# A change to a kernel

A Trainium2 kernel in Tile. Each change is traced through the code before it is run; then its result is given, and at the end why.

## The inputs

From the reference program:

~~~python
D_MODEL = 1024
BATCH = 1
SEQ = 1024
DEPTH = 1
CHUNK = 64
D_MIX = D_MODEL
GDN_HEADS = 4
GDN_HEAD_DIM = 128
GDN_WIDTH = GDN_HEADS * GDN_HEAD_DIM
SC_WIDTH = D_MIX - GDN_WIDTH
SC_GROUPS = 8
GDN_CONV = 4
SC_CONV = 3
D_FF = -(-8 * D_MODEL // (3 * 256)) * 256
RMS_EPS = 1e-6
L2_EPS = 1e-6
Q_OFF = 0
K_OFF = GDN_WIDTH
V_OFF = 2 * GDN_WIDTH
Z_OFF = 3 * GDN_WIDTH
A_OFF = 4 * GDN_WIDTH
BETA_OFF = A_OFF + GDN_HEADS
SCB_OFF = BETA_OFF + GDN_HEADS
SCC_OFF = SCB_OFF + SC_WIDTH
SCH_OFF = SCC_OFF + SC_WIDTH
D_IN = SCH_OFF + SC_WIDTH
kernel_name = "hybrid_gdn_shortconv_adaln_block"
_drawn_inputs = setup_inputs
def setup_inputs(seed: int = 0) -> dict:
    key = jax.random.key(seed)
    ks = jax.random.split(key, 20)
    f32 = jnp.float32
    nrm = lambda k, shape, scale: jax.random.normal(k, shape, f32) * scale
    dt = jnp.exp(jax.random.uniform(ks[8], (DEPTH, GDN_HEADS), f32, math.log(1e-3), math.log(1e-1)))
    return {
        "x": nrm(ks[0], (BATCH, SEQ, D_MODEL), 1.0),
        "c": nrm(ks[1], (BATCH, D_MODEL), 1.0),
        "w_ada": nrm(ks[2], (DEPTH, D_MODEL, 6 * D_MODEL), 0.5 * D_MODEL ** -0.5),
        "b_ada": nrm(ks[3], (DEPTH, 6 * D_MODEL), 0.02),
        "norm1_w": 1.0 + nrm(ks[4], (DEPTH, D_MODEL), 0.02),
        "w_in": nrm(ks[5], (DEPTH, D_MODEL, D_IN), D_MODEL ** -0.5),
        "conv_qkv_w": nrm(ks[6], (DEPTH, GDN_CONV, 3 * GDN_WIDTH), GDN_CONV ** -0.5),
        "A_log": jnp.log(jax.random.uniform(ks[7], (DEPTH, GDN_HEADS), f32, 1.0, 16.0)),
        "dt_bias": dt + jnp.log(-jnp.expm1(-dt)),
        "gdn_norm_w": 1.0 + nrm(ks[9], (DEPTH, GDN_HEAD_DIM), 0.02),
        "conv_short_w": nrm(ks[10], (DEPTH, SC_CONV, SC_WIDTH), SC_CONV ** -0.5),
        "w_out": nrm(ks[11], (DEPTH, D_MIX, D_MODEL), D_MIX ** -0.5),
        "norm2_w": 1.0 + nrm(ks[12], (DEPTH, D_MODEL), 0.02),
        "w_gate": nrm(ks[13], (DEPTH, D_MODEL, D_FF), D_MODEL ** -0.5),
        "w_up": nrm(ks[14], (DEPTH, D_MODEL, D_FF), D_MODEL ** -0.5),
        "w_down": nrm(ks[15], (DEPTH, D_FF, D_MODEL), D_FF ** -0.5),
        "norm_f_w": 1.0 + nrm(ks[16], (D_MODEL,), 0.02),
    }
def setup_inputs(seed=0):
    import zlib
    import numpy as np
    out = dict(_drawn_inputs(seed))
    spreads = {}
    factors = {'norm1_w': 5.691, 'gdn_norm_w': 64.0, 'norm2_w': 53.549, 'norm_f_w': 8.744}
    for name, (base, spread) in spreads.items():
        noise = np.random.default_rng([zlib.crc32(name.encode()), seed]).standard_normal(out[name].shape)
        drawn = base * np.exp(spread * noise) if base else spread * noise
        out[name] = __import__('jax').numpy.asarray(drawn.astype(out[name].dtype))
    for name, factor in factors.items():
        out[name] = (out[name] * factor).astype(out[name].dtype)
    return out
~~~

## The kernel

This version passes the check below. Parts that the changes do not touch are left out, as marked.

~~~python
import threading
from contextlib import ExitStack
import concourse.bass as bass
import concourse.tile as tile
from concourse import mybir
from concourse.masks import make_identity
from concourse._compat import with_exitstack
F32 = mybir.dt.float32
F32R = mybir.dt.float32r
BF16 = mybir.dt.bfloat16
AF = mybir.ActivationFunctionType
ALU = mybir.AluOpType
PSUM = bass.MemoryType.PSUM
DRAM = bass.MemoryType.DRAM
P = 128
HEAT = (4, 12, 16)
DMA_T = (1.8, 0.9)
D = 1024
KB = 8
NT = 8
HT = 512
NF = 22
EPS = 1e-6
MT_Q, MT_K, MT_V = 0, 4, 8
Z_COL = 1536
AB_COL = 2048
SCB_COL = 2056
SCC_COL = 2568
SCH_COL = 3080
RAW = 5
N_FLIGHT = 2
T_START = (8.6, 10.5, 11.1, 2.9, 2.9)
PIPE0 = 8.25
AHEAD_T = 0.5
HOLD = dict(pe=0.0, dve=0.12, act=0.12, sp=0.0, pool=0.0)
# ... lines 36 to 42 stand in the diff
STEPSD = STEPS[:4] + (STEPS[5], STEPS[4], STEPS[6])
A_IX = {n: i for i, n in enumerate(("A11", "A12", "S2", "S1", "S4", "S3", "A22"))}
B_IX = {n: i for i, n in enumerate(("T1", "T2", "T3", "T4", "B11", "B21", "B22"))}
@with_exitstack
def kernel_body(
    ctx: ExitStack,
    tc: tile.TileContext,
    x: bass.AP,
    x_t: bass.AP,
    c_cols: bass.AP,
    cols: bass.AP,
    w_mod: bass.AP,
    w_in0: bass.AP,
    w_in: bass.AP,
    w_ab: bass.AP,
    A_log: bass.AP,
    dt_bias: bass.AP,
    w_out: bass.AP,
    w_gate: bass.AP,
    w_up: bass.AP,
    w_down: bass.AP,
    norm_f_w: bass.AP,
    consts: bass.AP,
    out: bass.AP,
):
    nc = tc.nc
# ... lines 69 to 84 left out
    PE, DVE, ACT, POOL, SP = (Ordered(n, e) for n, e in (
        ("pe", nc.tensor), ("dve", nc.vector), ("act", nc.scalar), ("pool", nc.gpsimd), ("sp", nc.sync)))
# ... lines 87 to 92 left out
    def nm(s):
        n_id[0] += 1
        return f"{s}_{n_id[0]}"
# ... lines 96 to 98 left out
    cst = ctx.enter_context(tc.tile_pool(name="cst", bufs=1))
    hp_ = ctx.enter_context(tc.tile_pool(name="hp", bufs=1))
    wst = ctx.enter_context(tc.tile_pool(name="wst", bufs=1))
# ... lines 102 to 120 left out
    x2_scr = drp.tile([NT, P, D], F32, name="x2_scr", tag="x2_scr")
# ... lines 122 to 174 left out
    def split(raw, hi, lo, eng, hi_eng=ACT):
        cpy(hi_eng, hi, raw)
        eng.tensor_tensor(lo, raw, hi.bitcast(F32), ALU.subtract)
# ... lines 178 to 205 left out
    for i in range(2):
        dg = raw_t([P, 4, P])
        seq("dve", DVE.tensor_tensor(dg, bc1(ident, 4), bc2(c_act[:, 4 * i:4 * i + 4], P), ALU.mult))
        c_ps.append(misc.get())
# ... lines 210 to 217 left out
    def norm_rs(t, pool, tag, rs):
        junk = pool.tile([P, D], BF16, name=nm("jk"), tag="junk", bufs=1)
        st = pool.tile([P, 2], F32, name=nm("st"), tag=tag, bufs=4)
        ACT.activation(junk, t, AF.Square, scale=1.0 / 32.0, accum_out=st[:, 0:1])
        POOL.tensor_scalar(st[:, 1:2], st[:, 0:1], EPS, None, ALU.add)
        rsqrt_pow(rs, st[:, 1:2], 1)
# ... lines 224 to 227 left out
    seq("act", ACT.activation(warm, nhalf[:, 0:1], AF.Sqrt, scale=-1.0))
    for i, t in enumerate(x0):
        rs, s0, s1 = rs0[:, i:i + 1], st0[:, 2 * i:2 * i + 1], st0[:, 2 * i + 1:2 * i + 2]
        junk = sp.tile([P, D], BF16, name=nm("jk"), tag="junk", bufs=1)
        seq("act", ACT.activation(junk, t, AF.Square, scale=1.0 / 32.0, accum_out=s0))
        seq("act", ACT.activation(s1, s0, AF.Sqrt, bias=eps_c))
        seq("dve", DVE.reciprocal(rs, s1))
        if i < 2:
            seq("dve", DVE.tensor_scalar(t, t, rs, None, ALU.mult))
        elif i == 2:
            seq("dve", DVE.scalar_tensor_tensor(nb1, bac[:, 8:16], 1.0, n1c, ALU.add, ALU.mult))
            seq("dve", DVE.tensor_scalar(dgx[i], ident, rs, None, ALU.mult))
        else:
            seq("act", ACT.activation(dgx[i], ident, AF.Copy, scale=rs))
# ... lines 242 to 247 left out
        def tile(self, pool, shape, dtype, name, need=()):
            if self.sim.cur is not None:
                self.sim.request(["slot", self, need])
            t0, i = self.slots.pop(0)
            t = pool.tile(list(shape), dtype, name=nm(name), tag=f"{self.tag}{i}", bufs=1)
            self.sim.own(t, self, i, t0)
            return t
        def take(self, ids):
            self.slots = [s for s in self.slots if s[1] not in ids]
    class Sim:
# ... lines 258 to 271 left out
        def free(self, t):
            res, i = self.owner.pop(t.tensor.name)
            res.slots.append((max([a[4] for a in self.acc.get(t.tensor.name, [])] + [0.0]), i))
            res.slots.sort()
        def spawn(self, fn, prio, *args):
# ... lines 277 to 287 left out
            self.tasks.append(task)
# ... lines 289 to 293 left out
        def wait(self, cond):
            if not cond():
                self.request(["wait", cond])
        def region(self, ap):
            name = ap.tensor.name
            dims = [list(d) for d in ap.ap]
            if ap.space == bass.MemoryType.DRAM:
                whole = not ("y_scr" in name or "z_scr" in name)
                rs = D
            else:
                whole, rs = False, dims[0][0]
            if whole or rs == 0:
# ... lines 306 to 314 left out
        def cost(self, eng, op, a, k):
            outs, ins = [], []
            pos = [v for v in a if hasattr(v, "tensor")]
            if "out" in k:
                outs.append(k["out"])
            else:
                outs.append(pos.pop(0))
            ins += pos
            for n, v in k.items():
                if n != "out" and hasattr(v, "tensor"):
                    (outs if n == "accum_out" else ins).append(v)
# ... lines 326 to 335 left out
            elif op == "dma_start":
                busy, lat = 0.44, None
            elif eng == "act":
                big = max([n] + [v.free_size() for v in ins])
                busy = 0.15 + (0.1 if hasattr(k.get("scale"), "tensor") else 0.0) + big * 0.0007 + (0.19 if "accum_out" in k else 0.0)
                lat = busy + 0.25
                func = [v for v in a if isinstance(v, type(AF.Silu)) and v in (AF.Silu, AF.Exp, AF.Ln)] if op == "activation" else []
                if func:
                    table = str(func[0]).split(".")[-1]
            elif eng == "pool":
                busy = 1.1 if op == "tensor_tensor" else 0.1 + n * 0.0009 if op == "memset" else 0.65 if n >= 256 else 0.5
                lat = busy + 0.15
            else:
                big = max([n] + [v.free_size() for v in ins])
                sb = all(v.space != PSUM for v in outs + ins)
                if op == "memset":
                    busy = 0.08 + n * 0.0005
                elif sb and op in ("tensor_copy", "tensor_scalar"):
# ... lines 354 to 356 left out
                if "accum_out" in k:
# ... lines 358 to 371 left out
        def record(self, eng, outs, ins, end, read_end):
            for w, aps in ((False, ins), (True, outs)):
                for ap in aps:
# ... lines 375 to 378 left out
                    elif not w:
                        l[:] = [a for a in l if a[5] or not (a[6] == eng and p0 <= a[0] and a[1] <= p1 and f0 <= a[2] and a[3] <= f1)]
                    l.append([p0, p1, f0, f1, end if w else read_end, w, eng])
# ... lines 382 to 405 left out
        def resume(self, task):
# ... lines 407 to 413 left out
            elif r[0] == "error":
# ... lines 415 to 427 left out
        def run(self):
            while True:
                self.settle()
                best, cand = None, []
                for task in self.tasks:
# ... lines 433 to 438 left out
                    cand.append((prio(task), t, task["n"], r[1][r[2]], task))
# ... lines 440 to 460 left out
                self.idle.setdefault(eng, []).append((self.t[eng], t, busy, task["name"], "", outs[0].tensor.name))
# ... lines 462 to 478 left out
    sim = Sim(seq, dict(pe=T_START[0], dve=T_START[1], act=T_START[2], pool=T_START[3], sp=T_START[4]))
    mover[0] = sim
    sim.pipe = PIPE0
    for t, at in [(x0[0], 8.9), (x0[1], 9.8), (x0[2], 7.4), (x0[3], 8.4), (dgx[2], 10.2), (dgx[3], 11.1), (rs0, 10.7)] + [(cols_a, 5.0), (nb1, 9.7), (c_act, 4.0), (c_bc, 7.2)]:
        sim.acc[t.tensor.name] = [[0, P, 0, 1 << 30, at, True, None]]
# ... lines 484 to 501 left out
    def escale(dst, src, col):
        sim.either([("act", "activation", nc.scalar.activation, (dst, src, AF.Copy), dict(scale=col)),
# ... lines 504 to 514 left out
    done = set()
# ... lines 516 to 527 left out
    def sums0():
        cb = c_bc.rearrange("p a b c -> p (a b c)")
        for k in range(KB):
# ... lines 531 to 533 left out
            for s_, col in ((1, s1c), (0, b1c)):
                r = mods[:, 2 * k + s_:2 * k + s_ + 1]
                DVE.scalar_tensor_tensor(t[:, s_], t[:, s_], 1.0, cb, ALU.mult, ALU.mult, accum_out=r)
                if s_:
                    ACT.activation(s1c[:, k:k + 1], r, AF.Identity, bias=nb1[:, k:k + 1], scale=n1c[:, k:k + 1])
                else:
                    ACT.activation(b1c[:, k:k + 1], r, AF.Identity, bias=bac[:, k:k + 1])
# ... lines 541 to 543 left out
    def late_scale():
        sim.wait(lambda: 0 in h_hi)
        for i in (2, 3):
            ACT.activation(x0[i], x0[i], AF.Copy, scale=rs0[:, i:i + 1])
# ... lines 548 to 566 left out
    def h_make(k, h, ps, first=None):
        hf = hfs.tile(sp, [P, HT], F32, "hf")
        ACT.activation(h[:, 0, :], ps, AF.Identity, bias=b1c[:, k:k + 1], scale=s1c[:, k:k + 1])
        if first is not None:
            first[k] = h
        if first is not None:
            ACT.activation(hf, ps, AF.Identity, bias=b1c[:, k:k + 1], scale=s1c[:, k:k + 1])
        else:
            sim.either([("act", "activation", nc.scalar.activation, (hf, ps, AF.Identity), dict(bias=b1c[:, k:k + 1], scale=s1c[:, k:k + 1])),
# ... lines 576 to 646 left out
    def ab_phase(hf):
        sim.wait(lambda: "wab" in done and H[KB - 1][0] is not None and (hf == 0 or "h1" in done))
        ps = bank(chb, "ab")
# ... lines 650 to 678 left out
        ACT.activation(eb, ab[:, :, 4:8], AF.Exp, scale=-1.0)
# ... lines 680 to 686 left out
        DVE.reciprocal(rd, den)
        beta = sm("beta", cst, 2)
        DVE.tensor_scalar(eb, eb, 1.0, None, ALU.add)
        DVE.reciprocal(beta, eb)
# ... lines 691 to 719 left out
    def h1_load():
        sim.wait(lambda: "loads0" in done)
        for j in range(4):
            t = xp.tile([P, 2, HT], F32, name=nm("xt"), tag="x", bufs=8)
            dma(t, x_t[2 * j:2 * j + 2, :, HT:D].rearrange("k p c -> p k c"))
            x1t.append(t)
# ... lines 726 to 732 left out
    def h1_work():
        sim.wait(lambda: "x1" in done)
        while h1_left:
            k = h1_left.pop(0)
            h = h_slot(k, 1)
            hf = hfs.tile(sp, [P, HT], F32, "hf")
            DVE.scalar_tensor_tensor(hf, x1t[k // 2][:, k % 2], s1c[:, k:k + 1], RS, ALU.mult, ALU.mult)
            ACT.activation(h[:, 0, :], hf, AF.Identity, bias=b1c[:, k:k + 1])
# ... lines 741 to 743 left out
            if all(H[j][1] is not None for j in range(KB)):
# ... lines 745 to 748 left out
    def ev_c(i):
        def ev(ps, hf):
            t = prs.tile(b1p, [P, 515], F32, "ch")
# ... lines 752 to 807 left out
    todo = [(n[0], int(n[1]), (0, 1) if n[2] == "2" else (int(n[2]),)) for n in TASKS]
# ... lines 809 to 811 left out
    def loader():
        sim.wait(lambda: "loads0" in done)
        while todo:
            sim.wait(lambda: any(may(kd_, hv_) for kd_, _, hv_ in todo))
            kind, i, halves = todo.pop(next(n for n, (kd_, _, hv_) in enumerate(todo) if may(kd_, hv_)))
            for c0, hs, evac, start in tiles_of(kind, i, halves):
# ... lines 818 to 820 left out
                items.append(it)
                for n in range(2):
# ... lines 823 to 826 left out
                    sim.spawn(split_unit, lambda: PR["hurry"] if ready_u[0] < 2 else PR["split"], it, n, r)
# ... lines 828 to 870 left out
    def ev_o(ps, m):
# ... lines 872 to 875 left out
        if not sq_acc:
            sq_acc.append(wst.tile([P, HT], F32, name=nm("sq"), tag="aacc", bufs=1))
            ACT.activation(sq_acc[0], x_, AF.Square, scale=1.0 / 32.0)
            return
        r = raw()
        ACT.activation(r, x_, AF.Square, scale=1.0 / 32.0)
# ... lines 882 to 884 left out
    def ada():
# ... lines 886 to 888 left out
        for b in range(4):
            for m in range(KB):
                for ch in range(2):
                    cs = slice(ch * HT, (ch + 1) * HT)
                    r = raw()
                    dma(r, w_mod[m, :, b + 2, cs])
                    DVE.scalar_tensor_tensor(r, r, 1.0, cb[:, cs], ALU.mult, ALU.mult, accum_out=msum[:, ch, 8 * b + m:8 * b + m + 1])
# ... lines 896 to 901 left out
            elif b == 1:
# ... lines 903 to 905 left out
            elif b == 2:
# ... lines 907 to 913 left out
    heads = range(4)
    def decays(hf, h, dec):
        st = sc_[hf]
# ... lines 917 to 923 left out
        for t in range(4):
            ACT.activation(L[:, t, :], L[:, t, :], AF.Exp, bias=st["G"][:, t, h:h + 1], scale=-1.0)
        for t in range(4):
            ACT.activation(at[:, t, :], at[:, t, :], AF.Exp, bias=st["nG"][:, t, h:h + 1])
        DVE.tensor_copy(egl, qd[:, :, P - 1])
        dec[h] = dict(at=at, L=L, WQ=WQ, egl=egl)
    def stage_a(hf, h, dl, T, dec):
        st = sc_[hf]
        sim.wait(lambda: all((x, h, hf) in done for x in "kq") and h in dec)
        qk = qkT[h, hf]
        kv_, qv = qk[:, 0, :], qk[:, 1, :]
        hcol = lambda n: st[n][:, :, h]
# ... lines 936 to 942 left out
        junk = gt("jk", (P, P), BF16)
        for t in range(4):
            ACT.activation(junk, pk[:, tsl(t)], AF.Square, accum_out=ss[:, 0, t:t + 1])
        for t in range(4):
            escale(kt[:, t, :], pk[:, tsl(t)], st["kd"][:, t, h:h + 1])
# ... lines 948 to 954 left out
        DVE.reciprocal(av, nk)
# ... lines 956 to 988 left out
        for t in range(4):
            ACT.activation(junk, pq[:, tsl(t)], AF.Square, accum_out=ss[:, 1, t:t + 1])
        free(pq)
        free(junk)
# ... lines 993 to 1007 left out
            escale(us[hf][:, h, t, :], pv[:, tsl(t)], bv[:, t:t + 1])
        free(pv)
        free(bv)
        done.add(("vt", hf, h))
    Q_AT = {(0, 0): 32, (1, 0): 96, (0, 1): 0, (1, 1): 64}
    def merge(hf, h, T, XA, DD):
        t_ = T[h]
        L = t_["L"]
        sim.wait(lambda: ("a", hf, h) in done)
        pP = bank(chb, "P")
        for g in range(2):
            mm(v3(pP[:, 32 * g:32 * g + P], 4), L[:, 2 * g + 1, :], bc1(DD[:, 1, 2 * h + g, :], 4))
        ecopy(DD[:, 0, 2 * h:2 * h + 2, :], v3(pP[:, 0:64], 2))
        free(pP)
        Tt = t_["Tt"] = gt("Tt")
        X = xbd[0][:, 4 * h:4 * h + 4, :]
        DVE.transpose(flat(Tt), flat(X))
        ecopy(X[64:128, 0:4:2, 64:128], X[0:64, 1:4:2, 0:64])
        pQ = bank(chb, "Q")
        for g in range(2):
            mm(v3(pQ[:, 32 * g:32 * g + P], 4), XA[:, 2 * h + g, :], bc1(DD[:, 0, 2 * h + g, :], 4))
        for p in (1, 0):
            q = Q_AT[p, 1]
            ecopy(Tt[64:96, p:4:2, 96:128], v3(pQ[q:q + 32, 0:64], 2))
        ecopy(Tt[0:64, 0:4:2, 64:128], Tt[64:128, 1:4:2, 64:128])
        for p in range(2):
            q = Q_AT[p, 0]
# ... lines 1035 to 1041 stand in the diff
        free(L)
        PP = gt("PP", (P, P))
        ecopy(PP, pP[:, 0:P])
        free(pP)
        pQ = bank(chb, "Q")
        for g in range(2):
            mm(v3(pQ[:, 64 * g:64 * g + P], 2), X[:, 2 * g, :], bc1(PP[:, 64 * g:64 * g + 64], 2))
        free(PP)
        for p in range(2):
            ecopy(Tt[0:64, p:4:2, 64:128], v3(pQ[64 * p:64 * p + 64, 0:P], 2))
        free(pQ)
        if hf == 0:
            for q in (32, 96):
                POOL.memset(X[q:q + 32, 0:4:2, q - 32:q], 0.0)
        sim.wait(lambda: ("vt", hf, h) in done)
        done.add(("uw", hf, h))
    def turned(A, tmp):
        for n, to in enumerate((tmp, gp.tile([64, 512], F32, name="turn", tag="turn", bufs=1))):
            DVE.transpose(v3(to, 16), A[:, :, 16 * n:16 * n + 16].rearrange("p a b -> p b a"))
            for r in (1, 3, 0, 2):
                q = r // 2 * 32
                cpy(ACT if r % 2 else POOL, xbd[0][32 * r:32 * r + 32, :, 32 * r + 16 * n:32 * r + 16 * n + 16],
                    to[q:q + 32, :].rearrange("p (b t) -> p t b", b=16)[:, r % 2 * 16:r % 2 * 16 + 16, :])
    def gdn(hf):
        sim.wait(lambda: hf in sc_ and "gp" in done and (hf == 0 or ("chain", 0) in done))
        st = sc_[hf]
# ... lines 1068 to 1070 left out
        for h in heads:
# ... lines 1072 to 1076 left out
        sim.wait(lambda: all(("L", hf, h) in done for h in heads))
        A = gt("A", (64, 32, 32))
        tmp = gt("qs", (64, 512))
        dma(flat(A), dl)
        DVE.memset(flat(A)[:, 0:1024:33], 1.0)
        for j in range(1, 31):
            n = 31 - j
            tv = tmp[:, 0:n * j].rearrange("p (a b) -> p a b", a=n)
            DVE.tensor_tensor(tv, bc2(A[:, j + 1:32, j], j), bc1(A[:, j, 0:j], n), ALU.mult)
            DVE.tensor_tensor(A[:, j + 1:32, 0:j], A[:, j + 1:32, 0:j], tv, ALU.add)
        if hf:
            turned(A, tmp)
        else:
            dma(dx, flat(A))
        free(A)
        free(tmp)
        DD = gt("qs", (P, 2, 8, 32))
        XA = gt("A", (P, 8, P))
        POOL.memset(XA, 0.0)
        for r in (1, 3, 0, 2) if hf == 0 else ():
            dma2(xbd[0][32 * r:32 * r + 32, :, 32 * r:32 * r + 32], dx[r * 16:r * 16 + 16, :].rearrange("t (a b) -> a t b", a=32))
        for p in range(2):
            for c in range(2):
                q = 64 * c + 32
                ecopy(DD[64 * c + 32 * p:64 * c + 32 * p + 32, 0], xbd[0][q:q + 32, p::2, q:q + 32])
        for p in range(2):
            for c in range(2):
                q, m, r = 64 * c + 32 - 32 * p, Q_AT[p, c], 64 * c
                POOL.tensor_copy(XA[q:q + 32, :, m:m + 32], xbd[0][r:r + 32, p::2, r:r + 32])
# ... lines 1106 to 1112 stand in the diff
        VV = gt("A", (P, 2, 4, P))
        for t in range(4):
            V = VV[:, t % 2]
            first, last = hf == t == 0, hf == 1 and t == 3
            pO = bank(chb, "O")
            if not first:
                pA = bank(chb, "A")
                for h in heads:
                    mm(pA[:, tsl(h)], T[h]["WQ"][:, 0, t, :], S[h])
                for h in heads:
                    DVE.scalar_tensor_tensor(u[:, h, t, :], pA[:, tsl(h)], T[h]["bk"][:, t:t + 1], u[:, h, t, :], ALU.mult, ALU.add)
                free(pA)
                for h in heads:
                    mmo(pO[:, tsl(h)], T[h]["WQ"][:, 1, t, :], S[h], h == 0, False)
            pV = bank(chb, "V")
            for h in heads:
                mm(pV[:, tsl(h)], T[h]["Tt"][:, t, :], u[:, h, t, :])
            if t == 3:
                for h in heads:
                    free(T[h]["Tt"])
                    sim.spawn(zload, PR["out"], hf, h)
            ecopy(flat(V), pV)
            free(pV)
            if not last:
                pK = bank(chb, "K")
                for h in heads:
                    mm(pK[:, tsl(h)], T[h]["kt"][:, t, :], V[:, h, :])
                for h in heads:
# ... lines 1141 to 1146 left out
            for h in heads:
# ... lines 1148 to 1151 left out
        for h in heads:
# ... lines 1153 to 1155 left out
        for h in heads:
            sim.spawn(output, PR["out"], hf, h, T)
        sim.wait(lambda: all(("y", hf, h) in done for h in heads))
# ... lines 1159 to 1165 left out
    def output(hf, h, T):
        u = us[hf]
        o, nq = u[:, h], T[h]["nq"]
        so, junk, rn = gt("so", (P, 4)), gt("jk", (P, P), BF16), gt("ro", (P, 4))
        for t in range(4):
            ACT.activation(junk, o[:, t, :], AF.Square, accum_out=so[:, t:t + 1])
        free(junk)
# ... lines 1173 to 1180 left out
        py = bank(chb, "y")
# ... lines 1182 to 1199 left out
    def w_unit(k, ch, take, out_):
        r = raw()
        dma(r, wout[k * P:(k + 1) * P, ch * HT:(ch + 1) * HT])
# ... lines 1203 to 1231 left out
    def take_lx(n):
        def take():
            sim.wait(lambda: all(("uw", 1, h) in done for h in heads))
            if len(xbd) == 1:
                xbd.append(gp.tile([P, 4, HT], F32R, name="wu", tag="xbd", bufs=1))
# ... lines 1237 to 1245 left out
    def y0():
        sim.wait(lambda: "h0" in done and all(("y", 0, h) in done for h in heads) and all(("sc", i, 0) in done for i in range(4)))
# ... lines 1248 to 1262 left out
    def coordinator():
# ... lines 1264 to 1276 left out
        xbd.append(gp.tile([P, 16, P], F32, name="xbd", tag="xbd", bufs=1))
# ... lines 1278 to 1283 left out
        sim.wait(lambda: "filled" in done and live[0] == 0 and all(("vt", 1, h) in done for h in heads) and
                 all(("sc", i, hf) in done and ("z", i, hf) in done for i in range(4) for hf in range(2)))
        b1.__exit__(None, None, None)
        pools["x2"] = tc.tile_pool(name="x2p", bufs=1, side="right", reuse_waits="tile")
        x2p = pools["x2"].__enter__()
        for t in range(NT):
            x2.append(x2p.tile([P, D], F32, name=f"x2_{t}", tag=f"x2_{t}"))
        for i, m in enumerate(M_ORD):
# ... lines 1292 to 1294 left out
            else:
                sim.op("sp", "dma_start", lambda **kw: held.append(kw) or [], (), dict(out=x2[m], in_=x_t[m]))
# ... lines 1297 to 1302 left out
        sim.spawn(f, (lambda n=key: 0.3 + 0.01 * at_k[n] + PR[n] / 1000) if key in at_k else PR[key])
# ... lines 1304 to 1306 left out
    for hf in range(2):
# ... lines 1308 to 1311 left out
    sim.spawn(loader, PR["split"])
# ... lines 1313 to 1332 left out
        ps = bank_tile(b, "o")
# ... lines 1334 to 1346 left out
    def evict(m, ps):
        add_sq()
        DVE.scalar_tensor_tensor(x2h(m, 1), ps, g1c[:, m:m + 1], x2h(m, 1), ALU.mult, ALU.add)
        if 1 not in sq:
            sq[1] = wst.tile([P, HT], F32, name=nm("sq"), tag="aacc", bufs=1)
            ACT.activation(sq[1], x2h(m, 1), AF.Square, scale=1.0 / 32.0)
        else:
            sq_new[0] = raw_t()
            ACT.activation(sq_new[0], x2h(m, 1), AF.Square, scale=1.0 / 32.0)
        spill.append((x2t_scr[m], x2h(m, 1)))
# ... lines 1357 to 1362 left out
        ps = st_[hf] = bank_tile(b, "ss")
        for t in range(4):
            pmm(ps[:, t:t + 1], sq[hf][:, t * P:(t + 1) * P], ones[:, 0:1], True, True)
    def row_root(hf):
        ps = st_[hf]
        st = cst.tile([P, 8], F32, name=nm("st"), tag="n2", bufs=2)
        rs = st[:, 4:8]
        if hf:
            ACT.activation(st[:, 0:4], ps[:, 0:4], AF.Sqrt, bias=eps_c)
            DVE.reciprocal(rs, st[:, 0:4])
        else:
            DVE.tensor_scalar(st[:, 0:4], ps[:, 0:4], EPS, None, ALU.add)
            rsqrt_pow(rs, st[:, 0:4], 4)
# ... lines 1376 to 1381 left out
    def scale(m, hf):
        DVE.scalar_tensor_tensor(x2h(m, hf), x2h(m, hf), s2c[:, m:m + 1], RSb[hf], ALU.mult, ALU.mult)
    def halves(src, hi, lo, col=None):
        if col is None:
            ACT.copy(hi, src)
            low_q.append(lambda: DVE.tensor_tensor(lo, src, hi.bitcast(F32), ALU.subtract))
        else:
            ACT.activation(hi, src, AF.Identity, bias=col, scale=1.0)
            low_q.append(lambda: DVE.scalar_tensor_tensor(lo, src, col, hi.bitcast(F32), ALU.add, ALU.subtract))
# ... lines 1391 to 1418 left out
    def inner_last(a):
# ... lines 1420 to 1423 left out
        split(t[:, 0], q4[:, 0], q4[:, 1], DVE, DVE)
# ... lines 1425 to 1439 left out
    ps = w_out_t(M_ORD[0], OB[0])
# ... lines 1441 to 1445 left out
    ps = w_out_t(M_ORD[1], OB[1], lambda: row_bc(0, 6))
    nxt = [1, 2, 3]
    for n, m in enumerate((4, 5, 6, 7, 0, 1, 2, 3)):
        scale(m, 0)
# ... lines 1450 to 1465 left out
    ps = w_out_t(M_ORD[5], OB[5])
# ... lines 1467 to 1479 left out
    class Weights:
# ... lines 1481 to 1501 left out
        def sum(self, n, q_, a, b, op):
            if n in self.m:
                pass
            elif n == "S3":
                self.m[n], self.both[n] = self.m["A21"], self.both.get("A21")
            elif n == "S4":
                self.m[n], self.both[n] = self.m["A12"], self.both.get("A12")
            elif n == "S1" and self.p > 1:
# ... lines 1510 to 1517 left out
        def sum_n(self, n, q_=(0, 1)):
            if self.p > 1 and n in ("S1", "S2"):
                return self.sum(n, q_, *{"S2": ("A22", "S3", ALU.subtract), "S1": ("S2", "A11", ALU.add)}[n])
            self.sum(n, q_, *{"S1": ("A21", "A22", ALU.add), "S2": ("S1", "A11", ALU.subtract),
                          "S3": ("A11", "A21", ALU.subtract), "S4": ("A12", "S2", ALU.subtract)}[n])
# ... lines 1523 to 1571 left out
    def run(p, s, q_=(0, 1), ks=range(4)):
        b, an, bn, first = STEPS[s]
# ... lines 1574 to 1576 left out
        for q in q_:
            u, ps = W[p].u[an][q], bk[p][q][b]
# ... lines 1579 to 1593 left out
    def inner_t(i):
        if i < 3:
            L = [wst.tile([P, HT], F32, name=nm("tw"), tag="aacc", bufs=1), cst.tile([P, HT], F32, name=nm("tw"), tag="ct")]
        else:
            L = [ring3()]
            L.append(ring3() if i == 3 else L[0])
# ... lines 1600 to 1611 left out
        if i == 4:
            for a in (0, 1):
                raw_sum(a)
                q = B["B22"][a][:, :, HN:HT]
                split(L[a][:, 0], q[:, 0], q[:, 1], DVE, DVE)
# ... lines 1617 to 1684 left out
    def cc(p, n):
# ... lines 1686 to 1688 left out
        elif p == 0 and n == "u2":
# ... lines 1690 to 1713 left out
    def store(p, n, t):
        pend.append((am_scr[p, A_IX[n]], t))
# ... lines 1716 to 1724 left out
    def turn1(m):
        t = ring3()
        DVE.transpose(t, tb[m])
        for dst, src in rows_of(t, m, 1):
            pend.append((dst, src))
    NRAW = 8
    def quarter(j, i):
        fi, ch = divmod(i, 2)
        return wdown[(2 * j + fi) * P:(2 * j + fi + 1) * P, ch * HT:(ch + 1) * HT]
# ... lines 1734 to 1738 left out
    def part_of(i):
# ... lines 1740 to 1748 left out
        if i == 0:
            pend.append((bm[j, "T1"], neg))
        elif i == 1:
            pend.append((bm[j, "T3"], t))
            pend.append((bm[j, "T1"], t, 1))
        elif i == 3:
            pend.append((bm[j, "T2"], neg))
            pend.append((bm[j, "T3"], neg, 1) if j >= NRAW else (bm[j, "T3"], neg))
        else:
            pend.append((bm[j, "T4"], t))
        if j >= NRAW and i != 1:
            pend.append((bm[j, {0: "B11", 2: "B21", 3: "B22"}[i]], t))
    def part_sums(j, n):
# ... lines 1762 to 1764 left out
        elif n == 1:
            if j < NRAW:
                pend.append((bm[j, "T3"], b12, 1))
            pend.append((bm[j, "T2"], bm[j, "T1"], 1))
        elif n == 2:
            pend.append((bm[j, "T4"], bm[j, "T2"], 1))
    def part_step(p, n):
        j = min(p - 1, NRAW)
        if p == 1:
# ... lines 1774 to 1776 left out
            elif n == 2:
# ... lines 1778 to 1780 left out
        elif p <= NRAW:
# ... lines 1782 to 1784 left out
        elif n < 2:
# ... lines 1786 to 1788 left out
    def part_load(p, s):
# ... lines 1790 to 1793 left out
        elif s in (0, 3):
            load_one_part(j, s if p <= NRAW else {0: 0, 3: 1}[s] if p == NRAW + 1 else {0: 3, 3: 2}[s])
    def prep_load(j, get):
        for fi in (0, 1):
            for ch in (0, 1):
                bd[fi, ch] = get()
                dma(bd[fi, ch], wdown[(2 * j + fi) * P:(2 * j + fi + 1) * P, ch * HT:(ch + 1) * HT])
    def prep_gate(j):
        for (fi, ch) in ((0, 0), (0, 1), (1, 0), (1, 1)):
            DVE.tensor_tensor(bd[fi, ch], bd[fi, ch], row(ch), ALU.mult)
    def prep_sums(j, get):
# ... lines 1805 to 1812 left out
        for n, t in (("T1", t1), ("T3", b12), ("T2", t2_), ("T4", t4), ("B11", b11), ("B21", b21), ("B22", b22)):
            pend.append((bm[j, n], t))
    def block(p, s):
        w, n = W.get(p), W.get(p + 1)
        last = p == NP - 1
        if s == 0:
# ... lines 1819 to 1831 left out
            elif w:
# ... lines 1833 to 1837 left out
        elif s == 1:
# ... lines 1839 to 1843 left out
            elif w:
                w.sum_n("S4")
# ... lines 1846 to 1848 left out
            if p > 0:
# ... lines 1850 to 1854 left out
                store(o, "S4", a21)
            if p == 1:
                w.low("S1", 0)
                w.low("S1", 1)
                w.sum_n("S3")
# ... lines 1860 to 1863 left out
        elif s == 2:
# ... lines 1865 to 1868 left out
            w.cast("S3", 0)
            silu(p, "p1")
            w.cast("S3", 1)
            w.low("S3", 0)
            w.low("S3", 1)
            act(p, "p1")
            store(p, "A11", c[p]["p1"][0])
            if p == 1:
                w.sum_n("S4")
            if 3 <= p:
                turn1(p - 3)
        elif s == 3:
            keep(p, "u2", "X")
            if p >= FIRST2:
                w.inner_sums("S4")
# ... lines 1884 to 1887 left out
            else:
                w.mat("S4")
# ... lines 1890 to 1893 left out
        elif s == 4:
            keep(p, "z5", "Z")
            w.mat("A22")
            part_step(p, 1)
            if n:
                n.mat("A11")
                if p != FIRST2:
                    n.sum_n("S3")
            if last:
                first_mats(0, "A11", am_scr)
        elif s == 5:
# ... lines 1905 to 1908 left out
            if p == FIRST2:
                n.sum_n("S3")
            store(p, "A22", c[p]["z5"][0])
# ... lines 1912 to 1916 left out
        elif s == 6:
# ... lines 1918 to 1924 left out
            elif n:
# ... lines 1926 to 1932 left out
            elif n:
# ... lines 1934 to 1946 left out
    def sums_u2(p):
# ... lines 1948 to 1951 left out
        store(p, "S3", s3)
# ... lines 1953 to 1959 left out
    def group(n):
# ... lines 1961 to 1963 left out
        for j in range(n):
            if g[0] == "H":
                h = h_slot(g[1] + j, g[2])
                us.append((h[:, 0, :], h[:, 1, :]))
            else:
                t = hl_t([P, 2, HT]) if g[0] == "hl" else dp.tile([P, 2, HT], F32R, name=nm("wu"), tag="wu", bufs=8)
                us.append((t[:, 0, :], t[:, 1, :]))
# ... lines 1971 to 1976 left out
    def first_mats(i, n, _):
        dm[0, n] = group(4)
        for j, u in enumerate(dm[0, n]):
            split(first_raw[i][:, j], u[0], u[1], DVE)
# ... lines 1981 to 1983 left out
    for tag, shape, bufs in [(t, [P, 2, 4, P], 1) for t in ("S0", "S1")] + [(f"T2_{k}", [P, 2, HT], 1) for k in range(4)] + [("L", [P, 2, HT], 1)] + \
            [(f"{n}_{k}", [P, 2, HT], 1) for n in ("T3", "T4") for k in range(4)]:
        mp.tile(shape, F32R if tag[0] == "T" else F32, name=nm("room"), tag=tag, bufs=bufs)
    def run0(an, bn, banks, first, order=None, hooks={}):
        order = order or [(q, k) for q in (0, 1) for k in range(4)]
        n_mm = 0
        for q, k in order:
            x_ = B[bn][k]
            for n, (wi, xi) in enumerate(((0, 0), (0, 1), (1, 0))):
                pmm(banks[q], W[0].u[an][q][:, wi, k, :], x_[:, xi, :], first and k == 0 and n == 0, k == 3 and n == 2, not first)
# ... lines 1994 to 1996 left out
    def w_low(n, q):
        low_q.append(lambda: W[0].low(n, q))
    def cast_in(n, q, tag, bufs=1):
# ... lines 2000 to 2011 left out
    W[0].sum_n("S4")
    cast_in("S4", 0, "T4_2")
    cast_in("S4", 1, "T4_3")
    ACT.activation(warm, ones[:, 0:1], AF.Sqrt)
# ... lines 2016 to 2030 left out
    W[0].sum_n("S3")
# ... lines 2032 to 2035 left out
    cast_in("S3", 0, "S0")
# ... lines 2037 to 2040 left out
    scale(4, 1)
    for k in range(4):
        t_make("B22", k, x2h(4 + k, 1), b2c[:, 4 + k:5 + k])
        scale(5 + k if k < 3 else 0, 1)
        lows()
    run0("S4", "B22", b0["Z"], True, turns)
    keep(0, "p1", "X")
    ACT.activation(warm, ones[:, 0:1], AF.Silu)
    def t1(k):
        g0, g1 = x2h(k, 0), x2h(k, 1)
        DVE.tensor_tensor(g0, g1, g0, ALU.subtract)
        if k < 3:
            scale(k + 1, 1)
# ... lines 2054 to 2065 left out
    for n, make in enumerate((t1, t2, t3, t4)):
        for k in range(4):
# ... lines 2068 to 2071 left out
            elif k == 0 and n == 2:
                run0("S2", "T2", b0["X"], False, turns)
            elif k == 1 and n == 2:
                keep(0, "u2", "X")
            elif k == 0 and n == 3:
                run0("S3", "T3", b0["X"], False, turns)
            elif k == 1 and n == 3:
# ... lines 2079 to 2081 left out
            if n == 1 and k == 2:
                cast_in("S3", 1, "S1")
            if n == 3 and k == 0:
                for q in (0, 1):
                    W[0].cast("A22", q)
                    w_low("A22", q)
# ... lines 2088 to 2095 left out
    run0("A22", "T4", b0["X"], False, turns)
# ... lines 2097 to 2109 left out
    store(0, "A22", c[0]["z5"][0])
    def rest0():
# ... lines 2112 to 2122 left out
        store(0, "S3", s3)
    for p in range(1, NP):
        for s in range(7):
# ... lines 2126 to 2140 left out
            elif s == 2 and p > 1:
# ... lines 2142 to 2145 left out
            elif s == 5 and p >= FIRST2:
                inner2(p, ("m1", "m5", "m2", "m6", "m3", "m4"))
            elif s == 6 and p >= FIRST2:
# ... lines 2149 to 2158 left out
    dp = ctx.enter_context(tc.tile_pool(name="dp", bufs=1, side="left", reuse_waits="tile"))
    NRW = 16
    n_raw = [0]
    def ring():
# ... lines 2163 to 2165 left out
        return dp.tile([P, HT], F32, name=nm("rw"), tag="rw", bufs=NRW)
    seq_d = [(ci, s) for ci in range(len(CHUNKS)) for s in range(7)]
    names = [(ci, STEPSD[s][1:3]) for ci, s in seq_d]
    raws = {}
    def load_one(n, q, j):
        if n < len(seq_d):
            ci, ab = names[n]
            f0, nf = CHUNKS[ci]
# ... lines 2174 to 2176 left out
    def split_one(n, q, j):
        if n < len(seq_d):
            ci, ab = names[n]
            nf = CHUNKS[ci][1]
            if j < nf:
                if j == 0:
                    dm[ci, ab[q]] = group(nf)
                u = dm[ci, ab[q]][j]
                split(raws.pop((n, q, j)), u[0], u[1], DVE)
# ... lines 2186 to 2200 left out
    ACT.activation(warm, ones[:, 0:1], AF.Sqrt)
    flush()
    xq_ctx.__exit__(None, None, None)
    dq = ctx.enter_context(tc.tile_pool(name="dq", bufs=1, side="right", reuse_waits="tile"))
    xo = [dq.tile([P, D], F32, name=f"xo_{t}", tag=f"xo_{t}") for t in range(NT)]
    fst = [dp.tile([P, 4], F32, name=nm("fst"), tag=f"fst{t}") for t in range(NT)]
    nfb = dp.tile([P, D], F32, name="nfb", tag="nfb")
    bd_ = {}
    LASTC = len(CHUNKS) - 1
    ADDS = {"A11": (0, 0), "A12": (0, 0), "S2": (0, 1), "S1": (1, 1), "S4": (0, 1), "S3": (1, 1), "A22": (1, 0)}
    def prod_d(ci, s, i):
        b, an, bn, first = STEPSD[s]
        nf = CHUNKS[ci][1]
        sets = ((2, 3, 6, 7), (4, 5, 0, 1))
        if first:
            bd_[b, i] = bank_tile(sets[(ci + (b != "X")) % 2][i], "dn")
        ps = bd_[b, i]
        sl = slice(i * P, (i + 1) * P)
        for j in range(nf):
            a, u = dm[ci, an][j], dm[ci, bn][j]
            for m, (ai, ui) in enumerate(((0, 0), (0, 1), (1, 0))):
                pmm(ps, a[ai][:, sl], u[ui], first and j == 0 and m == 0, j == nf - 1 and m == 2, not first)
        return ps
    def add_out(ci, s, i, ps):
        an = STEPSD[s][1]
        hf, ch = ADDS[an]
        t = 4 * hf + i
        cs = slice(ch * HT, (ch + 1) * HT)
# ... lines 2229 to 2239 stand in the diff
            DVE.tensor_tensor(xo[t][:, cs], xo[t][:, cs], gates[5][:, cs], ALU.mult)
            POOL.dma_start(out=xo[t][:, cs], in_=x2_scr[t][:, cs], accum_op=ALU.add)
        if ci < LASTC:
            return
        st = fst[t]
        junk = dp.tile([P, HT], BF16, name=nm("jf"), tag="jf", bufs=2)
        ACT.activation(junk, xo[t][:, cs], AF.Square, scale=1.0 / 32.0, accum_out=st[:, ch:ch + 1])
        if an in ("A12", "S3"):
# ... lines 2248 to 2262 stand in the diff
            dst = outs[t * P:(t + 1) * P, cs]
            if t >= NT - 2 and ch == 1:
# ... lines 2265 to 2271 stand in the diff
    slots += [(n5, 0), (n5, 1), (n6, 0), (n5, 2), (n6, 1), (n5, 3), (n6, 2), (n6, 3)]
    adds, finals = [], []
    def settle(k):
# ... lines 2275 to 2284 stand in the diff
        adds.append((k + 1, (ci, s, i), ps))
        load_pair(n, i)
        if n == 7 and i == 0:
            dma(nfb, norm_f_w.partition_broadcast(P))
        if n in (7, 9) and i == 0:
            prep_load(NP - 2 + (n == 9), ring)
        settle(k)
        split_pair(n, i)
        if n in (8, 10) and i == 0:
            prep_gate(NP - 2 + (n == 10))
        if n in (8, 10) and i == 2:
            prep_sums(NP - 2 + (n == 10), ring)
        if n in (9, 11) and i == 0:
            flush()
        while finals and finals[0][0] <= k:
            final(finals.pop(0)[1])
    settle(len(slots))
    for _, t in finals:
        final(t)
def _laid_out(a):
    import numpy as np
    col = lambda v: v.reshape(-1, P).T
    w, wi = a["w_ada"][0], a["w_in"][0]
    d = {n: a[n] for n in ("x", "A_log", "dt_bias", "w_out", "w_gate", "w_up", "w_down", "norm_f_w")}
    d["x_t"] = a["x"][0].T.reshape(KB, P, D)
    d["c_cols"] = col(a["c"])
# ... lines 2311 to 2330 left out
def kernel(**inputs):
# ... lines 2332 to 2337 left out
    for name in _ARGS:
        a = _np.ascontiguousarray(laid[name])
        arrays[f"in_{name}_dram"] = a
        args.append(nc.dram_tensor(f"in_{name}_dram", a.shape, mybir.dt.from_np(a.dtype), kind="ExternalInput").ap())
    args.append(nc.dram_tensor("out_0_dram", (1, 1024, 1024), F32, kind="ExternalOutput").ap())
# ... lines 2343 to 2346 left out
~~~

## The check

Each version is built for the chip and then run in the instruction-level simulator with its race detector on. The run must end, and the outputs must be finite and agree with the reference within bounds. A version can fail by a data race, a semaphore race, a deadlock, NaN or inf, wrong values, a read of memory that it has not written, or a refusal by the build. The simulator fills memory that was never written with NaN and refuses most reads of bytes that still belong to an earlier tile. Tile gives a tile its slot at its first write; tiles of one tag take their slots in the order in which the code first writes them, while other ready work may be reordered; a deadlock over slots is found when the kernel is built. The race detector takes semaphore waits and drains, with what follows from them, as order. Queue order serves between TensorE's matmuls and transposes, except in the row-tile case below; on another engine it does not order a compute instruction's write after an earlier compute instruction's read, whatever the distance. It also counts as data races, when nothing orders them, two engines on one PSUM bank and 32-partition quadrant, reads included; two matmuls from different row tiles of one tiling mode into one bank and quadrant; and two Pool instructions in which different Q7 cores both read or both write the same 16 partitions, the cores being counted from each operand's start partition. A wait on an engine's compute instruction covers its earlier compute instructions. Most reads of SBUF or PSUM bytes last written under another tensor's name are refused, padding included.

## Change 1, to the kernel above

~~~diff
--- before.py
+++ after.py
@@ -36,7 +36,7 @@
 MARGIN = dict(pe=0.6)
 BIAS = dict(dve=0.3)
 PR = dict(sums0=0.35, x0=0.1, ada0=0.2, h0=0.3, late=0.31, w0=0.4, acc=0.5, load0=0.0, setup=0.2, hurry=0.5, chain=0, m=1, evac=1.2, a=2, v=2.5, ab=1.2, out=4, h1=1.3, split=3, y0=5, wu=5.5, x2=6, ada=7, fill=9)
-TASKS = "z00 s00 q30 q20 z12 z32 z22 z01 q31 q11 q01 q21 s32 s22 s10 s11 s01".split()
+TASKS = "z00 q30 q20 s00 z12 z32 z22 z01 q31 q11 q01 q21 s32 s22 s10 s11 s01".split()
 CHUNKS = [(0, 4), (4, 4), (8, 3)]
 STEPS = (("X", "A11", "B11", True), ("Y", "A12", "B21", True), ("X", "S2", "T2", False), ("Z", "S1", "T1", True),
          ("X", "S3", "T3", False), ("Z", "S4", "B22", False), ("X", "A22", "T4", False))
@@ -1035,7 +1035,7 @@
             ecopy(Tt[0:32, p:4:2, 32:64], v3(pQ[q:q + 32, 0:64], 2))
             DVE.transpose(X[q:q + 32, 0:4:2, q - 32:q], v3(pQ[q:q + 32, 0:64], 2))
         free(pQ)
-        done.add(("q", hf, h))
+        done.add(("mq", hf, h))
         pP = bank(chb, "P")
         for g in range(2):
             mm(v3(pP[:, 64 * g:64 * g + P], 2), L[:, 2 * g, :], bc1(Tt[:, 2 * g, 64:128], 2))
@@ -1106,7 +1106,7 @@
         DVE.transpose(flat(DD[:, 1]), flat(DD[:, 0]))
         for h in heads:
             sim.spawn(merge, PR["m"], hf, h, T, XA, DD)
-        sim.wait(lambda: all(("q", hf, h) in done for h in heads))
+        sim.wait(lambda: all(("mq", hf, h) in done for h in heads))
         free(XA)
         free(DD)
         sim.wait(lambda: all(("uw", hf, h) in done for h in heads))
@@ -2229,11 +2229,18 @@
         if ci == 0 and an in ("A11", "S2", "S1", "A22"):
             ACT.copy(xo[t][:, cs], ps)
             return
-        if ci == LASTC and an == "A22" and t == NT - 1:
-            DVE.reciprocal(fst[t - 1][:, 3:4], fst[t - 1][:, 2:3])
+        if ci == LASTC and an == "A22":
+            st = fst[t]
+            junk = dp.tile([P, HT], BF16, name=nm("jf"), tag="jf", bufs=2)
+            ACT.activation(junk, ps, AF.Square, scale=1.0 / 32.0, accum_out=st[:, 0:1])
+            ACT.activation(st[:, 2:3], st[:, 0:1], AF.Sqrt, bias=st[:, 1:2], scale=1.0)
+            DVE.reciprocal(st[:, 3:4], st[:, 2:3])
+            whole[t] = ps
+            final(t)
+            return
         DVE.tensor_tensor(xo[t][:, cs], xo[t][:, cs], ps, ALU.add)
-        if ci == LASTC and an == "A22" and t == NT - 1:
-            final(t - 1, (1,))
+        if ci == LASTC and an == "S3":
+            DVE.tensor_tensor(ps, ps, xo[t][:, 0:HT], ALU.add)
         if an not in ("A12", "S4", "S3", "A22"):
             return
         if ci == 1:
@@ -2248,15 +2255,10 @@
             POOL.tensor_scalar(st[:, ch:ch + 1], st[:, ch:ch + 1], EPS, None, ALU.add)
             if t >= NT - 2:
                 DVE.tensor_tensor(xo[t][:, cs], xo[t][:, cs], nfb[:, cs], ALU.mult)
-        elif t >= NT - 2:
-            if t == NT - 1:
-                final(t - 1, (0,))
-            ACT.activation(st[:, 2:3], st[:, 0:1], AF.Sqrt, bias=st[:, 1:2], scale=1.0)
-            if t == NT - 1:
-                DVE.reciprocal(st[:, 3:4], st[:, 2:3])
         else:
             POOL.tensor_tensor(st[:, 2:3], st[:, 0:1], st[:, 1:2], ALU.add)
             rsqrt_pow(st[:, 3:4], st[:, 2:3], 1)
+    whole = {}
     def final(t, chs=(1, 0)):
         for ch in chs:
             cs = slice(ch * HT, (ch + 1) * HT)
@@ -2265,7 +2267,7 @@
                 ACT.activation(xo[t][:, cs], xo[t][:, cs], AF.Copy, scale=fst[t][:, 3:4])
                 (ACT if t == NT - 1 else SP).dma_start(out=dst, in_=xo[t][:, cs])
             else:
-                DVE.scalar_tensor_tensor(xo[t][:, cs], xo[t][:, cs], fst[t][:, 3:4], nfb[:, cs], ALU.mult, ALU.mult)
+                DVE.scalar_tensor_tensor(xo[t][:, cs], xo[t][:, cs] if ch or t not in whole else whole[t], fst[t][:, 3:4], nfb[:, cs], ALU.mult, ALU.mult)
                 dma(dst, xo[t][:, cs])
     slots = [(n, i) for n in range(len(seq_d) - 2) for i in range(4)]
     n5, n6 = len(seq_d) - 2, len(seq_d) - 1
@@ -2275,10 +2277,9 @@
         while adds and adds[0][0] <= k:
             _, (ci, s, i), ps = adds.pop(0)
             add_out(ci, s, i, ps)
-            if ci == LASTC and STEPSD[s][1] in ("S4", "A22"):
+            if ci == LASTC and STEPSD[s][1] == "S4":
                 t = 4 * ADDS[STEPSD[s][1]][0] + i
-                if t != NT - 2:
-                    finals.append((k + 2, t))
+                finals.append((k + 2, t))
     for k, (n, i) in enumerate(slots):
         ci, s = seq_d[n]
         ps = prod_d(ci, s, i)
~~~

### Trace

1. The diff, hunk by hunk.
- `TASKS`: `s00` moves behind `q30 q20`; this alters the order in which `loader` pops `todo`.
- `merge`: the build-time key `("q", hf, h)` becomes `("mq", hf, h)`.
- `gdn`: the wait before `free(XA)` and `free(DD)` uses the new key.
- `add_out`, first part: for `LASTC`, `A22` the result is normed straight from `ps` (tag `jf`, `fst[t]`), and `final(t)` runs at once. For `LASTC`, `S3` DVE writes `ps += xo[t][:, 0:HT]` into PSUM.
- `add_out`, second part: the `t >= NT - 2` Sqrt branch goes.
- `whole = {}`; `final` reads `whole[t]` for `ch == 0`.
- `settle`: only `S4` queues `finals`.

2. The key rename. `stage_a` waits on `(x, h, hf) in done for x in "kq"`, so the old merge key `("q", hf, h)` shared a namespace with `("q", h, hf)`. After the rename `gdn` frees `XA` and `DD` only on merge's own key, which each `merge` adds after `free(pQ)`. After that line `merge` touches `L`, `Tt`, `X` and `PP`, never `XA` or `DD`. Does `stage_a` lose its producer? A merge for `(hf, h)` waits on `("a", hf, h)`, so `("q", 0, 0)` had to come from another writer already. That writer is in lines left out.

3. `TASKS`. The 17 names are the same set, and `loader` picks the first entry with `may(kd_, hv_)`. `may` and `tiles_of` are left out; nothing printed depends on `s00` preceding `q30`.

4. Step order. `STEPSD` is s0 X A11 (first), s1 Y A12 (first), s2 X S2, s3 Z S1 (first), s4 Z S4, s5 X S3, s6 X A22. Bank X accumulates A11, S2, S3, A22 across steps, with `pmm(..., first and j == 0 and m == 0, ...)` starting only at s0. For `ci = 2`, X uses `sets[0] = (2, 3, 6, 7)`; Y and Z use `sets[1] = (4, 5, 0, 1)`.

5. Emission order in the tail. `seq_d` has 21 entries, so `n5 = 19`, `n6 = 20`, and the first list has 76 slots (k = 0..75). In each trip `prod_d` is emitted before `settle(k)`, and an add is due at `k + 1`.
- k76 prod(n5,0); k77 prod(n5,1), add S3 i=0.
- k78 prod(n6,0), add S3 i=1; k79 prod(n5,2), add A22 i=0.
- k80 prod(n6,1), add S3 i=2; k81 prod(n5,3), add A22 i=1.
- k82 prod(n6,2), add S3 i=3; k83 prod(n6,3), add A22 i=2; `settle(84)` adds A22 i=3.

For every i the S3 add precedes the A22 matmuls on that bank: 77<78, 78<80, 80<82, 82<83. The seed write is emitted before the accumulation, and Tile orders DVE write then PE write on one tile.

6. Does the A22 matmul add to the DVE-written seed or overwrite it? The Trainium skill, PSUM — Partial Sum Buffer, states that VectorE writes neither set nor clear the written-bits, and that a matmul without `first_mm` accumulates where the bit is set; it warns that a seed is lost where an earlier `first_mm` left bits clear. Here `ps` is added to `xo[t][:, cs]` of width `HT = 512` fp32, one whole bank on 128 partitions (`a[ai][:, sl]`). The s0 start cleared the bank and set all 512 columns. S2 and S3 carry no start. Y (s1) and Z (s3) start in banks 4, 5, 0, 1, away from X. The bits are set, so A22 accumulates. The body of `pmm` is left out.

7. Values. Before, `xo[t][:, 0:HT]` for t = 4..7 received X after A22 through `ADDS["A22"] = (1, 0)`. No other step writes `(1, 0)`: S1 and S3 give `(1, 1)`. Now the S3 step first does `xo[t][:, cs] += ps` with `cs` the upper half and the unseeded X, then `ps += xo[t][:, 0:HT]`. After A22 the bank holds X plus the running lower half, the same sum as before up to fp32 rounding order. The running half was written at ci 0 (`ACT.copy`) and ci 1 (add, gate, accumulate DMA of `x2_scr`), all earlier in program order under the name `xo_t`.

8. Legality of `DVE.tensor_tensor(ps, ps, xo[t][:, 0:HT], ALU.add)`: fp32 output to PSUM, one PSUM tensor input, one SBUF input. The same page allows at most one PSUM tensor input, which holds. `scalar_tensor_tensor(xo, whole[t], fst, nfb)` also has one PSUM tensor; `nfb` and the scalar sit in SBUF from partition 0. ACT Square reads PSUM and writes bf16 to SBUF `junk`, which is legal. Its DVE neighbour only reads `ps`, and the write-after-read on one tile is a tracked dependency.

9. The norm for t = 4..7. S3 has `ch = 1`: Square accumulates into `st[:, 1:2]`, then POOL adds `EPS`. A22 now writes `st[:, 0:1]` from `ps`, then `Sqrt(st0 + st1)` into column 2 and the reciprocal into column 3. All four columns are written before they are read: for i=0 S3 at k77, A22 at k79; for i=3 k82, then k84. The scale 1/32 squared over both halves gives the mean over 1024. The argument is at least `EPS`, so it stays finite.

10. `nfb` once per element? For t = 4, 5 `final` takes the `else` branch for both halves and multiplies by `nfb`. For t = 6, 7 the upper half was multiplied at S3 (`if t >= NT - 2`), after the Square read, and `final` applies only the `Copy` scale; the lower half uses the `else` branch with `whole[t]`. Each half is scaled once and stored once.

11. Removed block and `finals`. The old code finished t = 6 inside t = 7's add; now each of t = 4..7 finishes in its own add, and only S4 (t = 0..3) queues `finals`. For those, `t not in whole`, and at `LASTC` the remaining `else` is reached only by S4. Due times are k+2 with adds at k73..76, so 75..78. All eight row tiles are stored exactly once. `whole` is assigned before the loop that calls `add_out`.

12. Bank collision? ACT Square reads `ps` and DVE later reads `whole[t]`. The DVE read needs `fst[t][:, 3:4]`, from the reciprocal, from Sqrt, from the Square's accumulator, so that chain orders them. At S3 ACT reads `xo`, not `ps`. PE meanwhile writes other banks of (2, 3, 6, 7), each a separate tile. No `bank_tile` call follows s3 of `ci = 2`, so holding X longer blocks no slot.

13. Tag `jf` with `bufs=2`: each `junk` has one ACT write and no reader, the count per tile is unchanged (S3 and A22), and slots are taken in program order, so no cycle forms.

14. Weighing. No printed line shows a fault. The riskiest new access is the DVE seed into bank X in the middle of an accumulation; it is closed by `first` being false for S3 and A22 in `STEPSD`, by the bank sets of step 4, and by the slot order of step 5. The residual risk lies in the rescheduled first part (steps 2 and 3) and in `pmm`, whose lines are left out. The forecast is a pass.

Verdict before the run: it passes the check (chance of passing: 80 in 100).

### Result

The version passed the check. It also gave the right result on a Trainium2 chip.

## Why change 1 passed

A near version read memory that it had not written, or went out of bounds:

~~~text
RuntimeError: Attempt to read data for sbuf tensor qkT_486_2371 (id: 362) accessed memory that's potentially conflicting with
  - qkT_204_812 (line 252, id: 137)
~~~

From that version to this one (the hunks that bear on the fault; 4 others are left out):

~~~diff
--- before.py
+++ after.py
@@ -1036,5 +1036,5 @@
             DVE.transpose(X[q:q + 32, 0:4:2, q - 32:q], v3(pQ[q:q + 32, 0:64], 2))
         free(pQ)
-        done.add(("q", hf, h))
+        done.add(("mq", hf, h))
         pP = bank(chb, "P")
         for g in range(2):
@@ -1107,5 +1107,5 @@
         for h in heads:
             sim.spawn(merge, PR["m"], hf, h, T, XA, DD)
-        sim.wait(lambda: all(("q", hf, h) in done for h in heads))
+        sim.wait(lambda: all(("mq", hf, h) in done for h in heads))
         free(XA)
         free(DD)
~~~

The weak place is the build-time set `done`. `stage_a` waits on `(x, h, hf) in done for x in "kq"` before it reads `qkT[h, hf]`, while the near version's `merge` adds `("q", hf, h)`, with the indices swapped. Four keys coincide: (0,0), (0,1), (1,0), (1,1). Three are added only after the `stage_a` that wants them has run. The fourth, from `merge` with hf 0, h 1, meets the wait of `stage_a` for hf 1, h 0. Its read of `qv = qk[:, 1, :]` can then be emitted before that half is written. That fits the message: `qkT_486_2371` is read while the bytes still belong to `qkT_204_812`. The message names no head, so this pair is likely, not shown.

Tile orders a read only after writes already emitted, so the keys that gate the emission decide. `done.add(("mq", hf, h))` leaves the wait to the true writer, whose lines are left out. The first kernel has the same collision; likely only its `TASKS` order protected it.

The DVE seed into bank X holds because `first` is false for S3 and A22. The Trainium skill, PSUM — Partial Sum Buffer, says such matmuls add where an earlier matmul set the bit; the chip run agrees.

The trace in hindsight. Steps 5 and 6 decided the tail: the counts 76 slots, 77<78, 78<80, 80<82, 82<83 and `sets[0] = (2, 3, 6, 7)` recount as given. Step 2 saw the shared namespace but tested only `("q", 0, 0)`. It missed `("q", 0, 1)`, the key that can release `stage_a` for hf 1, h 0 early, so it did not see that the rename is what removes this early release. Steps 2, 3 and 6 rested on left-out lines: the key's writer, `may`, `tiles_of`, `pmm`. The pass settles the doubt over the rescheduled first part, and the right result on the chip settles the seed and `pmm`.

To carry over. When a change reorders tasks in a kernel whose emission order is gated by keys in a build-time set, list every writer and waiter of each key with real indices; a key written as (hf, h) and awaited as (h, hf) can release a read before its tile is written.
